# Reordering around the even layer's output projection: the ScalarE gate activation against the final-state copies, the TensorE group-norm sums against the projection's early halves, and the length of a TensorE filler before expert dispatch

A Trainium2 kernel in raw Bass, reviewed for correctness before it was run.

## The reference

~~~python
import math
import jax, jax.numpy as jnp
from jax import lax
import numpy as np
D_MODEL = 1024
BATCH = 1
SEQ = 256
DEPTH = 2
DEC_BATCH = 8
DEC_SEQ = 1
PAST_LEN = 2048
PAGE_SIZE = 128
N_EVEN = (DEPTH + 1) // 2
N_ODD = DEPTH // 2
SSD_HEAD_DIM = 64
SSD_HEADS = 16
D_SSD = SSD_HEADS * SSD_HEAD_DIM
SSD_GROUPS = 4
SSD_HEADS_PER_GROUP = SSD_HEADS // SSD_GROUPS
SSD_STATE = 128
SSD_CONV = 4
SSD_CHUNK = 128
SSD_CONV_DIM = D_SSD + 2 * SSD_GROUPS * SSD_STATE
DT_MIN = 0.001
DT_MAX = 0.1
GMLP_CHUNK = 128
GMLP_GROUPS = 8
D_GMLP = D_MODEL
GMLP_GROUP_DIM = D_GMLP // GMLP_GROUPS
IN_DIM = D_SSD + SSD_CONV_DIM + SSD_HEADS + 2 * D_GMLP
MIX_DIM = D_SSD + D_GMLP
D_CONF = D_MODEL
CONF_KERNEL = 31
D_FF = 2816
N_EXPERTS = 8
TOP_K = 2
RMS_EPS = 1e-6
LN_EPS = 1e-5
kernel_name = "hybrid_ssd_gmlp_conformer_moe_step"
def rmsnorm(x, g):
    xf = x.astype(jnp.float32)
    y = xf * lax.rsqrt(jnp.mean(xf * xf, axis=-1, keepdims=True) + RMS_EPS)
    return (y * g.astype(jnp.float32)).astype(x.dtype)
def layernorm(x, g, b):
    xf = x.astype(jnp.float32)
    mu = jnp.mean(xf, axis=-1, keepdims=True)
    var = jnp.mean(jnp.square(xf - mu), axis=-1, keepdims=True)
    y = (xf - mu) * lax.rsqrt(var + LN_EPS) * g.astype(jnp.float32) + b.astype(jnp.float32)
    return y.astype(x.dtype)
def pad_len(a, new_len):
    return jnp.pad(a, [(0, 0), (0, new_len - a.shape[1])] + [(0, 0)] * (a.ndim - 2))
def causal_dwconv(x, buf, w, b):
    xp = jnp.concatenate([buf.astype(x.dtype), x], axis=1)
    y = lax.conv_general_dilated(xp, w[:, None, :].astype(x.dtype), window_strides=(1,), padding='VALID',
                                 dimension_numbers=('NWC', 'WIO', 'NWC'), feature_group_count=x.shape[-1])
    return y + b.astype(x.dtype), xp[:, xp.shape[1] - (w.shape[0] - 1):]
def segsum(a):
    t = a.shape[-1]
    cs = jnp.cumsum(a, axis=-1)
    seg = cs[..., :, None] - cs[..., None, :]
    return jnp.where(jnp.tril(jnp.ones((t, t), dtype=bool)), seg, -jnp.inf)
def ssd_chunked(xdt, a_dt, bm, cm, init_state):
    bsz, L = xdt.shape[:2]
    t = min(L, SSD_CHUNK)
    nc = -(-L // t)
    lp = nc * t
    xc = pad_len(xdt, lp).reshape(bsz, nc, t, SSD_GROUPS, SSD_HEADS_PER_GROUP, SSD_HEAD_DIM)
    ac = pad_len(a_dt, lp).reshape(bsz, nc, t, SSD_GROUPS, SSD_HEADS_PER_GROUP).transpose(0, 3, 4, 1, 2)
    bc = pad_len(bm, lp).reshape(bsz, nc, t, SSD_GROUPS, SSD_STATE)
    cc = pad_len(cm, lp).reshape(bsz, nc, t, SSD_GROUPS, SSD_STATE)
    a_cs = jnp.cumsum(ac, axis=-1)
    decay_in = jnp.exp(segsum(ac))
    cb = jnp.einsum('bclgn,bcsgn->bcgls', cc, bc)
    y_diag = jnp.einsum('bcgls,bgrcls,bcsgrp->bclgrp', cb, decay_in, xc)
    decay_to_end = jnp.exp(a_cs[..., -1:] - a_cs)
    chunk_states = jnp.einsum('bclgn,bgrcl,bclgrp->bcgrpn', bc, decay_to_end, xc)
    chunk_states = jnp.concatenate([init_state[:, None], chunk_states], axis=1)
    a_last = jnp.pad(a_cs[..., -1], [(0, 0), (0, 0), (0, 0), (1, 0)])
    decay_chunk = jnp.exp(segsum(a_last))
    states = jnp.einsum('bgrzc,bcgrpn->bzgrpn', decay_chunk, chunk_states)
    prev_states, final_state = states[:, :-1], states[:, -1]
    y_off = jnp.einsum('bclgn,bcgrpn,bgrcl->bclgrp', cc, prev_states, jnp.exp(a_cs))
    y = (y_diag + y_off).reshape(bsz, lp, SSD_GROUPS, SSD_HEADS_PER_GROUP, SSD_HEAD_DIM)[:, :L]
    return y, final_state
def gated_group_rmsnorm(y, z, g):
    bsz, L, _ = y.shape
    yf = y.astype(jnp.float32) * jax.nn.silu(z.astype(jnp.float32))
    yg = yf.reshape(bsz, L, SSD_GROUPS, D_SSD // SSD_GROUPS)
    yg = yg * lax.rsqrt(jnp.mean(yg * yg, axis=-1, keepdims=True) + RMS_EPS)
    return (yg.reshape(bsz, L, D_SSD) * g.astype(jnp.float32)).astype(z.dtype)
def chunk_gmlp(u, v, ln_g, ln_b, w_s, b_s):
    u = jax.nn.gelu(u)
    v = layernorm(jax.nn.gelu(v), ln_g, ln_b)
    bsz, L, _ = v.shape
    t = min(L, GMLP_CHUNK)
    nc = -(-L // t)
    lp = nc * t
    vp = pad_len(v, lp).reshape(bsz, nc, t, GMLP_GROUPS, GMLP_GROUP_DIM)
    ws = jnp.where(jnp.tril(jnp.ones((t, t), dtype=bool)), w_s[:, :t, :t], 0.0).astype(v.dtype)
    mixed = jnp.einsum('gij,bcjgd->bcigd', ws, vp) + b_s[:, :t].T.astype(v.dtype)[None, None, :, :, None]
    mixed = mixed.reshape(bsz, lp, D_GMLP)[:, :L]
    return u * mixed, v
def swiglu(h, wg, wu, wd):
    return (jax.nn.silu(h @ wg) * (h @ wu)) @ wd
def moe_swiglu(h, router, wg, wu, wd):
    logits = (h @ router).astype(jnp.float32)
    top_v, top_i = lax.top_k(logits, TOP_K)
    gates = jax.nn.softmax(top_v, axis=-1)
    out = jnp.zeros_like(h)
    for e in range(N_EXPERTS):
        gate_e = jnp.sum(jnp.where(top_i == e, gates, 0.0), axis=-1)[..., None].astype(h.dtype)
        out = out + gate_e * swiglu(h, wg[e], wu[e], wd[e])
    return out
def even_mixer(h, ssm_state, conv_buf, p, i):
    bsz, L, _ = h.shape
    f32 = jnp.float32
    proj = h @ p['w_in_even'][i]
    s1 = D_SSD
    s2 = s1 + SSD_CONV_DIM
    s3 = s2 + SSD_HEADS
    s4 = s3 + D_GMLP
    z, xbc, dt_raw, u, v = jnp.split(proj, [s1, s2, s3, s4], axis=-1)
    xbc, new_buf = causal_dwconv(xbc, conv_buf, p['ssd_conv_w'][i], p['ssd_conv_b'][i])
    xbc = jax.nn.silu(xbc)
    xs, bm, cm = jnp.split(xbc, [D_SSD, D_SSD + SSD_GROUPS * SSD_STATE], axis=-1)
    xs = xs.astype(f32).reshape(bsz, L, SSD_GROUPS, SSD_HEADS_PER_GROUP, SSD_HEAD_DIM)
    bm = bm.astype(f32).reshape(bsz, L, SSD_GROUPS, SSD_STATE)
    cm = cm.astype(f32).reshape(bsz, L, SSD_GROUPS, SSD_STATE)
    dt = jax.nn.softplus(dt_raw.astype(f32) + p['ssd_dt_bias'][i].astype(f32))
    dt = dt.reshape(bsz, L, SSD_GROUPS, SSD_HEADS_PER_GROUP)
    a = -jnp.exp(p['ssd_a_log'][i].astype(f32)).reshape(SSD_GROUPS, SSD_HEADS_PER_GROUP)
    init = ssm_state.astype(f32).reshape(bsz, SSD_GROUPS, SSD_HEADS_PER_GROUP, SSD_HEAD_DIM, SSD_STATE)
    y, final = ssd_chunked(xs * dt[..., None], dt * a, bm, cm, init)
    d_skip = p['ssd_d'][i].astype(f32).reshape(SSD_GROUPS, SSD_HEADS_PER_GROUP)[:, :, None]
    y = (y + d_skip * xs).reshape(bsz, L, D_SSD)
    y = gated_group_rmsnorm(y, z, p['ssd_norm'][i])
    g_out, v_rows = chunk_gmlp(u, v, p['gmlp_ln_g'][i], p['gmlp_ln_b'][i], p['gmlp_w_s'][i], p['gmlp_b_s'][i])
    mix = jnp.concatenate([y, g_out], axis=-1) @ p['w_out_even'][i]
    new_state = final.reshape(bsz, SSD_HEADS, SSD_HEAD_DIM, SSD_STATE).astype(ssm_state.dtype)
    return mix, new_state, new_buf.astype(conv_buf.dtype), v_rows
def conformer_conv(h, conv_buf, p, i):
    a = h @ p['conf_w1'][i] + p['conf_b1'][i]
    val, gate = jnp.split(a, 2, axis=-1)
    a = val * jax.nn.sigmoid(gate)
    c, new_buf = causal_dwconv(a, conv_buf, p['conf_dw_w'][i], p['conf_dw_b'][i])
    c = jax.nn.silu(layernorm(c, p['conf_ln_g'][i], p['conf_ln_b'][i]))
    return c @ p['conf_w2'][i] + p['conf_b2'][i], new_buf.astype(conv_buf.dtype)
def trunk(x, ssm_states, ssd_bufs, conf_bufs, p):
    new_ssm, new_ssd_buf, new_conf_buf, v_rows = [], [], [], []
    for layer in range(DEPTH):
        i = layer // 2
        if layer % 2 == 0:
            mix, s, cb, vr = even_mixer(rmsnorm(x, p['norm_mix_even'][i]), ssm_states[i], ssd_bufs[i], p, i)
            new_ssm.append(s)
            new_ssd_buf.append(cb)
            v_rows.append(vr)
            x = x + mix
            x = x + swiglu(rmsnorm(x, p['norm_ffn_even'][i]), p['ffn_w_gate'][i], p['ffn_w_up'][i], p['ffn_w_down'][i])
        else:
            mix, cb = conformer_conv(rmsnorm(x, p['norm_mix_odd'][i]), conf_bufs[i], p, i)
            new_conf_buf.append(cb)
            x = x + mix
            x = x + moe_swiglu(rmsnorm(x, p['norm_ffn_odd'][i]), p['moe_router'][i], p['moe_w_gate'][i],
                               p['moe_w_up'][i], p['moe_w_down'][i])
    y = rmsnorm(x, p['final_norm'])
    return y, jnp.stack(new_ssm), jnp.stack(new_ssd_buf), jnp.stack(new_conf_buf), jnp.stack(v_rows)
def setup_inputs(seed: int = 0) -> dict:
    key = jax.random.key(seed)
    ks = iter(jax.random.split(key, 48))
    def nrm(shape, scale):
        return scale * jax.random.normal(next(ks), shape, jnp.float32)
    def gain(shape):
        return 1.0 + nrm(shape, 0.05)
    dt0 = jnp.exp(jax.random.uniform(next(ks), (N_EVEN, SSD_HEADS), jnp.float32,
                                     minval=math.log(DT_MIN), maxval=math.log(DT_MAX)))
    dt_bias = dt0 + jnp.log(-jnp.expm1(-dt0))
    a_log = jnp.log(jax.random.uniform(next(ks), (N_EVEN, SSD_HEADS), jnp.float32, minval=1.0, maxval=16.0))
    return {
        'x_prompt': nrm((BATCH, SEQ, D_MODEL), 1.0),
        'x_sample': nrm((DEC_BATCH, DEC_SEQ, D_MODEL), 1.0),
        'state_ssm': nrm((N_EVEN, DEC_BATCH, SSD_HEADS, SSD_HEAD_DIM, SSD_STATE), 0.1),
        'state_ssd_conv': nrm((N_EVEN, DEC_BATCH, SSD_CONV - 1, SSD_CONV_DIM), 1.0),
        'state_conf_conv': nrm((N_ODD, DEC_BATCH, CONF_KERNEL - 1, D_CONF), 0.5),
        'norm_mix_even': gain((N_EVEN, D_MODEL)),
        'w_in_even': nrm((N_EVEN, D_MODEL, IN_DIM), D_MODEL ** -0.5),
        'ssd_conv_w': nrm((N_EVEN, SSD_CONV, SSD_CONV_DIM), SSD_CONV ** -0.5),
        'ssd_conv_b': nrm((N_EVEN, SSD_CONV_DIM), 0.02),
        'ssd_dt_bias': dt_bias,
        'ssd_a_log': a_log,
        'ssd_d': gain((N_EVEN, SSD_HEADS)),
        'ssd_norm': gain((N_EVEN, D_SSD)),
        'gmlp_ln_g': gain((N_EVEN, D_GMLP)),
        'gmlp_ln_b': nrm((N_EVEN, D_GMLP), 0.02),
        'gmlp_w_s': nrm((N_EVEN, GMLP_GROUPS, GMLP_CHUNK, GMLP_CHUNK), GMLP_CHUNK ** -0.5),
        'gmlp_b_s': 1.0 + nrm((N_EVEN, GMLP_GROUPS, GMLP_CHUNK), 0.1),
        'w_out_even': nrm((N_EVEN, MIX_DIM, D_MODEL), MIX_DIM ** -0.5),
        'norm_ffn_even': gain((N_EVEN, D_MODEL)),
        'ffn_w_gate': nrm((N_EVEN, D_MODEL, D_FF), D_MODEL ** -0.5),
        'ffn_w_up': nrm((N_EVEN, D_MODEL, D_FF), D_MODEL ** -0.5),
        'ffn_w_down': nrm((N_EVEN, D_FF, D_MODEL), D_FF ** -0.5),
        'norm_mix_odd': gain((N_ODD, D_MODEL)),
        'conf_w1': nrm((N_ODD, D_MODEL, 2 * D_CONF), D_MODEL ** -0.5),
        'conf_b1': nrm((N_ODD, 2 * D_CONF), 0.02),
        'conf_dw_w': nrm((N_ODD, CONF_KERNEL, D_CONF), CONF_KERNEL ** -0.5),
        'conf_dw_b': nrm((N_ODD, D_CONF), 0.02),
        'conf_ln_g': gain((N_ODD, D_CONF)),
        'conf_ln_b': nrm((N_ODD, D_CONF), 0.02),
        'conf_w2': nrm((N_ODD, D_CONF, D_MODEL), D_CONF ** -0.5),
        'conf_b2': nrm((N_ODD, D_MODEL), 0.02),
        'norm_ffn_odd': gain((N_ODD, D_MODEL)),
        'moe_router': nrm((N_ODD, D_MODEL, N_EXPERTS), D_MODEL ** -0.5),
        'moe_w_gate': nrm((N_ODD, N_EXPERTS, D_MODEL, D_FF), D_MODEL ** -0.5),
        'moe_w_up': nrm((N_ODD, N_EXPERTS, D_MODEL, D_FF), D_MODEL ** -0.5),
        'moe_w_down': nrm((N_ODD, N_EXPERTS, D_FF, D_MODEL), D_FF ** -0.5),
        'final_norm': gain((D_MODEL,)),
    }
def reference(x_prompt, x_sample, state_ssm, state_ssd_conv, state_conf_conv,
              norm_mix_even, w_in_even, ssd_conv_w, ssd_conv_b, ssd_dt_bias, ssd_a_log, ssd_d, ssd_norm,
              gmlp_ln_g, gmlp_ln_b, gmlp_w_s, gmlp_b_s, w_out_even,
              norm_ffn_even, ffn_w_gate, ffn_w_up, ffn_w_down,
              norm_mix_odd, conf_w1, conf_b1, conf_dw_w, conf_dw_b, conf_ln_g, conf_ln_b, conf_w2, conf_b2,
              norm_ffn_odd, moe_router, moe_w_gate, moe_w_up, moe_w_down, final_norm):
    p = dict(norm_mix_even=norm_mix_even, w_in_even=w_in_even, ssd_conv_w=ssd_conv_w, ssd_conv_b=ssd_conv_b,
             ssd_dt_bias=ssd_dt_bias, ssd_a_log=ssd_a_log, ssd_d=ssd_d, ssd_norm=ssd_norm,
             gmlp_ln_g=gmlp_ln_g, gmlp_ln_b=gmlp_ln_b, gmlp_w_s=gmlp_w_s, gmlp_b_s=gmlp_b_s,
             w_out_even=w_out_even, norm_ffn_even=norm_ffn_even, ffn_w_gate=ffn_w_gate, ffn_w_up=ffn_w_up,
             ffn_w_down=ffn_w_down, norm_mix_odd=norm_mix_odd, conf_w1=conf_w1, conf_b1=conf_b1,
             conf_dw_w=conf_dw_w, conf_dw_b=conf_dw_b, conf_ln_g=conf_ln_g, conf_ln_b=conf_ln_b,
             conf_w2=conf_w2, conf_b2=conf_b2, norm_ffn_odd=norm_ffn_odd, moe_router=moe_router,
             moe_w_gate=moe_w_gate, moe_w_up=moe_w_up, moe_w_down=moe_w_down, final_norm=final_norm)
    bp = x_prompt.shape[0]
    ssm0 = jnp.zeros((N_EVEN, bp) + state_ssm.shape[2:], state_ssm.dtype)
    ssd_buf0 = jnp.zeros((N_EVEN, bp) + state_ssd_conv.shape[2:], state_ssd_conv.dtype)
    conf_buf0 = jnp.zeros((N_ODD, bp) + state_conf_conv.shape[2:], state_conf_conv.dtype)
    y_prompt, ssm_p, ssd_conv_p, conf_conv_p, _v_prompt = trunk(x_prompt, ssm0, ssd_buf0, conf_buf0, p)
    y_sample, ssm_s, ssd_conv_s, conf_conv_s, gmlp_v_s = trunk(x_sample, state_ssm, state_ssd_conv,
                                                               state_conf_conv, p)
    return (y_prompt, y_sample, ssm_p, ssd_conv_p, conf_conv_p, ssm_s, ssd_conv_s, conf_conv_s, gmlp_v_s)
_drawn_inputs = setup_inputs
def setup_inputs(seed=0):
    import zlib
    import numpy as np
    out = dict(_drawn_inputs(seed))
    spreads = {}
    factors = {'gmlp_ln_b': 2.799, 'conf_ln_b': 3.323}
    for name, (base, spread) in spreads.items():
        noise = np.random.default_rng([zlib.crc32(name.encode()), seed]).standard_normal(out[name].shape)
        drawn = base * np.exp(spread * noise) if base else spread * noise
        out[name] = __import__('jax').numpy.asarray(drawn.astype(out[name].dtype))
    for name, factor in factors.items():
        out[name] = (out[name] * factor).astype(out[name].dtype)
    return out
~~~

## The kernel before

This version passed the check below.

Parts that the change does not touch are left out, as marked.

~~~python
from contextlib import ExitStack
import concourse.bass as bass
from concourse import mybir
F32 = mybir.dt.float32
I32 = mybir.dt.int32
ALU = mybir.AluOpType
ACT = mybir.ActivationFunctionType
AX = mybir.AxisListType
P = 128
D = 1024
DC = D // P
TP = 256
TS = 8
T = TP + TS
BLK = 3
ROWS = (P, P, TS)
XBC = 16
HEADS = 16
HD = 64
GR = 4
NST = 128
FF = 2816
FC = FF // P
EXP = 8
FIRST_EXPERT = 0
SEQ_RANK = (0, 2, 4, 3, 5, 1, 6, 7)
SEQ_CAP = (64, 96, 64, 96, 64, 128, 64, 64)
STATIC = 7
XROUNDS = 4
SCAT = DC // 2
PIECES = 24
RING_PIECES = 12
RING_COLS = 33792
UPS = DC
DOWNS = 2 * DC
SEGS = ((0, 3), (3, 6), (6, 9), (9, 11))
WIDE = [P * (b1 - b0) for b0, b1 in SEGS]
HALF = 11 * P
CUT = 510
GATE_BANKS = {64: (0, 1, 2, 3), 96: (6, 7, 0, 1, 2, 3), P: (0, 1, 2, 6, 7, 3)}
UP_BANKS = {64: (6, 7, 0, 1), 96: (6, 7, 0, 1, 2, 3), P: (0, 1, 2, 6, 7, 3)}
FULLS = {cap: len(banks) - 1 for cap, banks in GATE_BANKS.items()}
HTK = (0, 2, 4, 1, 3, 5)
# ... lines 44 to 59 left out
EXITS = {cap: exits(cap) for cap in (64, 96, P)}
# ... lines 61 to 66 left out
TURNS = {cap: turns(cap) for cap in (64, 96, P)}
TURNS_FIRST = {64: 2, 96: 3, P: 6}
TURNS_OF_DOWN = {64: (1, 2, 3, 4), 96: (3, 4, 5, 6), P: (5, 5, 6, 8)}
# ... lines 70 to 85 left out
COLS, STARTS, LAST_OVER, PIECE_SLOT = piece_table()
EARLY = (7, 0, 1, 6, 8, 2, 3, 4, 5, 9, 10, 11)
EARLY_WAIT = {7: ("cg", 7), 1: ("taps", 4), 6: ("taps", 6), 8: ("taps", 7), 2: ("w2", 3), 4: ("w2", 7), 10: ("ht", 5)}
SLOT_SEMS = ("w_slot0", "mw1", "w_slot1", "w_small0", "w_slot2", "w_small1", "mw6", "w_slot3", "mw8", "w_small2", "mw10",
             "mw11")
KC = 31
PE_CHUNKS = (4, 5, 6, 7)
DVE_CHUNKS = (0, 1, 2, 3)
TAPS_BETWEEN = 15
MEANS_AFTER = ((), (0, 4), (1, 5), (6, 7, 2, 3))
TG = 8
CB = 32
REPL = TP + 4 * (TG - 1)
ITEMS = 1 + EXP * XROUNDS
LOADS = FF // 256
RMS_EPS = 1e-6
LN_EPS = 1e-5
NEG_BIG = -1e30
PARAMS = (("norm_mix_even", 8), ("ssd_conv_b", 16), ("ssd_norm", 8), ("gmlp_ln_g", 8), ("gmlp_ln_b", 8),
          ("norm_ffn_even", 8), ("norm_mix_odd", 8), ("conf_b1", 16), ("conf_dw_b", 8), ("conf_ln_g", 8),
          ("conf_ln_b", 8), ("conf_b2", 8), ("norm_ffn_odd", 8))
COL = {}
for _name, _n in PARAMS:
    COL[_name] = sum(n for _, n in PARAMS[:len(COL)])
PROWS = sum(n for _, n in PARAMS)
COL["ssd_conv_w"] = 128
COL["conf_dw_w"] = 256
def psum_tiles():
# ... lines 114 to 152 left out
    for i in range(9):
        if i < 8:
            add(("z", i), ("z_raw", i + 1))
            add(("cb", i), ("m_ready", i + 1))
            add(("cr", i), *((("seg_ready", 4 * i + 4),) + ((("ecs_ready", i - 3),) if i >= 4 else ())))
# ... lines 158 to 160 left out
        if i >= 1:
            add(("y", i - 1), ("y_ready", 2 * i))
    for g in range(GR):
        add(("gn", g), ("gn_read", g + 1))
    for c in range(DC):
        add(("wo", c), ("res_ready", c + 1))
# ... lines 167 to 211 left out
USES = bank_uses()
STEP4 = USES[EXP]["start"][0] - USES[EXP - 1]["start"][0]
STEP5 = USES[EXP]["start"][1] - USES[EXP - 1]["start"][1]
EXIT_BASE = [sum(len(EXITS[SEQ_CAP[k]]) for k in range(s)) for s in range(EXP)]
TURN_BASE = [sum(len(TURNS[SEQ_CAP[k]]) for k in range(s)) for s in range(EXP)]
FULL_BASE = [sum(FULLS[SEQ_CAP[k]] for k in range(s)) for s in range(EXP)]
XEXITS, XTURNS, XFULLS = len(EXITS[SEQ_CAP[STATIC]]), len(TURNS[SEQ_CAP[STATIC]]), FULLS[SEQ_CAP[STATIC]]
def build(nc, i, o):
    TILES = psum_tiles()
    NUM = {name: n for n, (name, _) in enumerate(TILES)}
    RING = 7
    ctx = ExitStack()
    with ctx:
        def sb(name, cols, dt=F32, parts=P):
            return ctx.enter_context(nc.sbuf_tensor(name, [parts, cols], dt))
        sems = {}
        def sem(name):
            if name not in sems:
                sems[name] = ctx.enter_context(nc.semaphore(name))
# ... lines 231 to 244 left out
        XT = XTt[:, :].rearrange("p (c t) -> p c t", c=DC)
        H = Ht[:, :].rearrange("p (c t) -> p c t", c=DC)
        ident = sb("ident", P)
        ones = sb("ones", P)
        par = sb("par", 512)
        iota = sb("iota", P)
# ... lines 251 to 265 left out
        GV = reg(8496, DC * T).rearrange("p (c t) -> p c t", c=DC)
# ... lines 267 to 284 left out
        Z = mix[:, 0:DC, :]
        U = mix[:, DC:XBC, :]
# ... lines 287 to 304 left out
        Cs = scr(10240, 1024).rearrange("p (s r l) -> p s r l", s=2, r=4)
        SQ1 = scr(7168, DC * T).rearrange("p (c t) -> p c t", c=DC)
        odd = scr(10240, P)[0:HEADS, :]
        dtown = scr(10368, P)[0:HEADS, :].rearrange("h (c j) -> h c j", c=DC)
# ... lines 309 to 311 left out
        bcd = nc.dram_tensor("sample_rows", [TS, 1024], F32).ap()
        BCS = [BCr[:, :, 0:512], BCr[:, :, 512:1024], scr(0, 1024).rearrange("p (s n) -> p s n", s=2),
               big[:, 24576:25600].rearrange("p (s n) -> p s n", s=2)]
        BC_OF = (0, 1, 3, 2, 0, 1, 0, 3)
        BC_FREE = {4: 1, 5: 2, 6: 5, 7: 3}
        BC_ALL = [16 * BC_OF.count(n) for n in range(4)]
        BC_COUNT = [16 * (BC_OF[:k].count(BC_OF[k]) + 1) for k in range(TS)]
        HT = reg(0, FC * T).rearrange("p (f t) -> p f t", f=FC)
        NPE = len(PE_CHUNKS)
# ... lines 321 to 331 left out
        CC = reg(CA0 + 8240, DC * T).rearrange("p (c t) -> p c t", c=DC)
# ... lines 333 to 338 left out
        spread = [nc.dram_tensor(f"spread{n}", [P, REPL + 3], F32).ap() for n in range(NPE)]
# ... lines 340 to 345 left out
        hT32 = hTt[:, HALF:HALF + 2 * WIDE[0]].rearrange("p (y b h r j) -> p y b h r j", y=2, h=2, r=2, j=32)
        accT = reg(8704, DC * T).rearrange("p (c t) -> p c t", c=DC)
        yout = both[:, 0:BLK * D].rearrange("p (k d) -> p k d", k=BLK)
        ysb = reg(11776, 1024)
# ... lines 350 to 354 left out
        L = rt[:, 0:24]
# ... lines 356 to 371 left out
        NT = EXP + EXP * XROUNDS + 2
# ... lines 373 to 389 left out
        LAST_BANK = ((1, 3), (0, 2), (7, 5))
# ... lines 391 to 398 left out
        hrows = nc.dram_tensor("hrows", [T, D], F32).ap()
        psum = [ctx.enter_context(nc.psum_tensor(f"ps{b}", [P, 512], F32)) for b in range(8)]
        STAT = psum[7]
# ... lines 402 to 410 left out
        NSM = len(small_steps)
        NBIG = len(big_steps)
        LAST_TILE = [("xbc", 4 * k + 3) for k in range(4)] + [(x, 4 * k + 3) for x in "vuz" for k in range(2)]
# ... lines 414 to 417 left out
        DMAS = {"in": 1, "out": 1, "ffn": 2, "down": 1, "conf1": 2, "conf2": 1}
        STEP = {}
# ... lines 420 to 425 left out
        REP_SEMS = [(f"w_small{n}", arrived[f"w_small{n}"]) for n in range(3)] + [(f"copied{n}", BC_ALL[n]) for n in (2, 3)]
        for n in range(3):
            arrived[f"w_small{n}"] += 64
        PIECE_SEMS = [(name, arrived.get(name, 0)) for name in SLOT_SEMS]
# ... lines 430 to 447 left out
        def _(sp):
# ... lines 449 to 472 left out
            for s in small_steps + big_steps:
# ... lines 474 to 478 left out
                elif n < NSM + 2:
                    sp.wait_ge(sem("side_stored"), 32)
                    sp.wait_ge(sem("crow_stored"), 32)
                    filled(sp, ("gn", GR - 1))
                elif n < NSM + 4:
                    filled(sp, LAST_TILE[NSM - 1])
# ... lines 485 to 582 left out
        def _(pool):
# ... lines 584 to 591 left out
            g.affine_select(out=ident[:, :], in_=ident[:, :], compare_op=ALU.not_equal, fill=1.0, base=0,
                            pattern=[[-1, P]], channel_multiplier=1).then_inc(sem("const_ready"), 1)
            g.memset(ones[:, :], 1.0).then_inc(sem("const_ready"), 1)
            then(g.memset(esel, 0.0))
            g.affine_select(out=esel.rearrange("h c (s m) -> h c s m", s=2),
# ... lines 597 to 697 left out
        def _(act):
# ... lines 699 to 703 left out
            def square(k, c, SQ):
                if k == 0:
                    act.wait_ge(sem("xT_ready"), 6)
                else:
                    act.wait_ge(sem("res_ready"), 8 * (k - 1) + c + 1)
                a.activation(SQ[:, c, :], (accT if k == 3 else XT)[:, c, :], ACT.Square).then_inc(sem("sq_ready"), 1)
            def load_root_table():
                a.activation(eps[:, 2:3], eps[:, 0:1], ACT.Sqrt)
# ... lines 712 to 728 left out
            for c in range(XBC + 2):
# ... lines 730 to 735 left out
                if c >= 2:
                    act.wait_ge(sem("conv_ready"), c - 1)
                    a.activation(xc[:, c - 2, 0:TP], xc[:, c - 2, 0:TP], ACT.Silu).then_inc(sem("xc_ready"), 1)
            act.wait_ge(sem("convs_ready"), 1)
            a.activation(xc[:, :, TP:T], xc[:, :, TP:T], ACT.Silu).then_inc(sem("xc_ready"), 1)
            act.wait_ge(sem("dt_raw"), 2)
            a.activation(dtm, dtx, ACT.Abs).then_inc(sem("dt_act"), 1)
            act.wait_ge(sem("dt_act"), 1)
            a.activation(dtm, dtm, ACT.Exp, scale=-1.0).then_inc(sem("dt_act"), 1)
            act.wait_ge(sem("dt_act"), 2)
            a.activation(dtm, dtm, ACT.Ln, bias=ones[:, 0:1]).then_inc(sem("dt_act"), 1)
            act.wait_ge(sem("dtp_loaded"), 32)
            a.activation(arep, arep, ACT.Exp).then_inc(sem("dt_act"), 1)
# ... lines 749 to 777 left out
            for k in range(DC):
                filled(act, ("u", k))
                a.activation(U[:, k, :], tile(("u", k))[:, 0:T], ACT.Gelu_apprx_tanh).then_inc(sem("u_ready"), 1)
                if k in (1, 4):
                    part = ("lnv_mean_part", "lnv_var_part")[k // 4]
                    act.wait_ge(sem("stat_full"), STATS.index(part) + 1)
                    a.activation(SQ1[:, 0, :], STAT[:, 0:T], ACT.Copy, scale=1.0 / 32).then_inc(sem("stat_read"), 1)
                if k in (1, 2, 6, 7):
                    sample_bc((1, 2, 6, 7).index(k) + 4)
                if k == 3:
                    for c in range(DC):
                        act.wait_ge(sem("gv_cent"), c + 1)
                        a.activation(SQ1[:, c, :], GV[:, c, :], ACT.Square).then_inc(sem("vsq_ready"), 1)
                if k == 4:
                    load_root_table()
                    root("lnv_var", 1)
            act.wait_ge(sem("tot_ready"), 2)
            a.activation(wend, wend, ACT.Exp).then_inc(sem("wend_ready"), 1)
            a.activation(wfin, wfin, ACT.Exp).then_inc(sem("wend_ready"), 1)
            for q in range(2):
                filled(act, ("Btok", q))
                a.activation(Btok[:, q, :], tile(("Btok", q))[:, :], ACT.Copy).then_inc(sem("btok_ready"), 1)
            for k in range(2):
                filled(act, ("vrow", k))
                a.activation(vrows[:, 512 * k:512 * (k + 1)], tile(("vrow", k))[0:TS, :], ACT.Copy).then_inc(
                    sem("vrow_ready"), 1)
            act.wait_ge(sem("vrow_ready"), 2)
            act.dma_start(o["gmlp_v"][0].rearrange("b s d -> (b s) d"), vrows).then_inc(sem("side_stored"), 16)
            for k in range(4):
                filled(act, ("vtok", k))
                a.activation(vtok[:, k // 2, 512 * (k % 2):512 * (k % 2) + 512], tile(("vtok", k))[:, :],
                             ACT.Copy).then_inc(sem("vtok_ready"), 1)
            for k in range(2):
                filled(act, ("prevT", k))
                a.activation(prevT[:, 512 * k:512 * (k + 1)], tile(("prevT", k))[:, :], ACT.Copy).then_inc(
                    sem("prevT_ready"), 1)
            for k in range(8):
                filled(act, ("z", k))
                a.activation(Z[:, k, :], tile(("z", k))[:, 0:T], ACT.Copy).then_inc(sem("z_raw"), 1)
                act.wait_ge(sem("seg_ready"), 4 * k + 4)
                a.activation(dec[:, k % 2], dec[:, k % 2], ACT.Exp).then_inc(sem("dec_ready"), 1)
                if k >= 4:
                    if k >= 6:
                        act.wait_ge(sem("cs_scaled"), k - 5)
                    a.activation(ecs[:, k % 2], tile(("cr", k))[:, :].rearrange("p (r l) -> p r l", r=4),
                                 ACT.Exp).then_inc(sem("ecs_ready"), 1)
            act.wait_ge(sem("z_raw"), 8)
            a.activation(Z, Z, ACT.Silu).then_inc(sem("z_raw"), 1)
            for k in range(2):
                filled(act, ("fst", k))
                a.activation(fsto[:, 512 * k:512 * (k + 1)], tile(("fst", k))[:, :], ACT.Copy).then_inc(
                    sem("fst_ready"), 1)
            act.wait_ge(sem("fst_ready"), 2)
            act.dma_start(o["ssm_prompt"][0, 0].rearrange("(c r) p n -> (r p) c n", r=2),
                          fsto.rearrange("p (c n) -> p c n", c=DC)).then_inc(sem("side_stored"), 16)
            load_root_table()
            for c in range(DC):
                act.wait_ge(sem("gated"), c + 1)
                a.activation(SQ1[:, c, :], Z[:, c, :], ACT.Square).then_inc(sem("gsq_ready"), 1)
            for g in range(GR):
                filled(act, ("gn", g))
                if g >= 2:
                    act.wait_ge(sem("yn_ready"), 2 * g - 2)
                a.activation((rstd, muS)[g % 2][:, :], tile(("gn", g))[:, 0:T], ACT.Sqrt, scale=1.0 / 256,
                             bias=eps[:, 0:1]).then_inc(sem("gn_read"), 1)
            for c in range(DC):
                square(1, c, SQ2)
            root("norm1", 0)
            crd = i["state_conf_conv"][0].rearrange("(s b) k d -> (b k) s d", s=2)
            for b in range(4):
                act.wait_ge(sem(f"st_stored{b}"), 32)
            act.dma_start(ccr[0:120], crd).then_inc(sem("ccr_loaded"), 16)
            for f in range(FC):
                act.wait_ge(sem("fg_scaled"), f + 1)
                a.activation(siluG[:, f % 2, :], siluG[:, f % 2, :], ACT.Silu).then_inc(sem("fg_ready"), 1)
            for k in range(4):
                filled(act, ("cbT", k))
                a.activation(ccb[:, 480 * k:480 * (k + 1)], tile(("cbT", k))[:, 0:480], ACT.Copy).then_inc(
                    sem("ccb_ready"), 1)
            load_root_table()
            for c in range(DC):
                square(2, c, SQ2)
            root("norm2", 0)
            def replicate(n):
                c = PE_CHUNKS[n]
                act.wait_ge(sem("ca_ready"), c + 1)
                if n >= 2:
                    act.wait_ge(sem(REP_SEMS[n - 2][0]), REP_SEMS[n - 2][1] + 64)
                act.dma_start(spread[n], ca[:, c, 0:REPL + 3]).then_inc(sem(f"copied{n % 2}"), 16)
            for c in range(DC):
                bcol = COL["conf_b1"] + 8 + c
                if c:
                    filled(act, ("cg", c))
                    gate_in = tile(("cg", c))[:, 0:T]
                else:
                    act.wait_ge(sem("fg_scaled"), FC + 1)
# ... lines 874 to 891 left out
            for c in range(DC):
                act.wait_ge(sem("cc_norm"), c + 1)
                gcol, bcol = COL["conf_ln_g"] + c, COL["conf_ln_b"] + c
                a.activation(CC[:, c, :], CC[:, c, :], ACT.Silu, bias=par[:, bcol:bcol + 1],
                             scale=par[:, gcol:gcol + 1]).then_inc(sem("cc_ready"), 1)
            for k in range(2):
# ... lines 898 to 922 left out
            def moe_item(s, t):
                cap = SEQ_CAP[s]
                used = PIECES * s + t * PIECES
                def silu(bank, p0, p1, r, a0, nb, q0, q1, at):
# ... lines 927 to 930 left out
                    a.activation(act_view(p0, p1, r, a0, nb, q0, q1), exit_view(GATE_BANKS[cap][bank], p0, p1, nb, q0, q1, at),
                                 ACT.Silu).then_inc(sem("moe_silu"), 1)
                def columns(n):
                    bank = TURNS[cap][n][0]
# ... lines 935 to 980 left out
        def _(dve):
# ... lines 982 to 1085 left out
            def sample_in(k):
                dve.wait_ge(sem(f"copied{BC_OF[k]}"), BC_COUNT[k])
                v.tensor_tensor(
                    t2.rearrange("p (g r n) -> p g r n", g=GR, r=2),
                    bc(BCS[BC_OF[k]][:, 0].rearrange("p (g n) -> p g n", g=GR), 2, [P, GR, 2, NST]),
                    bc(sxd[:, :, k].rearrange("p (g r) -> p g r", r=2), 3, [P, GR, 2, NST]),
                    ALU.mult).then_inc(sem("t2_ready"), 1)
                dve.wait_ge(sem("t2_ready"), k + 1)
# ... lines 1094 to 1096 left out
            def sample_out(k):
                dve.wait_ge(sem("st_new"), k + 1)
                v.tensor_tensor(
                    t3.rearrange("p (g r n) -> p g r n", g=GR, r=2),
                    bc(BCS[BC_OF[k]][:, 1].rearrange("p (g n) -> p g n", g=GR), 2, [P, GR, 2, NST]),
                    st[:, k % 4].rearrange("p (g r) n -> p g r n", r=2), ALU.mult).then_inc(sem("sy_mul"), 1)
                dve.wait_ge(sem("sy_mul"), k + 1)
# ... lines 1104 to 1192 left out
            then(v.tensor_tensor(xsm, xsm, sy, ALU.add))
            dve.wait_ge(sem("z_raw"), 9)
            dve.wait_ge(sem("y_ready"), 16)
            for c in range(DC):
                v.tensor_tensor(Z[:, c, :], Z[:, c, :], xc[:, c, :], ALU.mult).then_inc(sem("gated"), 1)
            for g in range(GR):
                dve.wait_ge(sem("gsq_ready"), 2 * g + 2)
                v.tensor_tensor(SQ1[:, 2 * g, :], SQ1[:, 2 * g, :], SQ1[:, 2 * g + 1, :], ALU.add).then_inc(
                    sem("gated"), 1)
            for g in range(GR):
                root = (rstd, muS)[g % 2]
                dve.wait_ge(sem("gn_read"), g + 1)
# ... lines 1205 to 1210 left out
            def residual(k, name, bias=None, gain=None):
                for c in range(DC):
# ... lines 1213 to 1221 left out
                    src = tile((name, c))[:, 0:T]
                    sums = accT if k == 2 else XT
                    if bias:
                        ins = v.scalar_tensor_tensor(out=sums[:, c, :], in0=src, scalar=col(bias, c), in1=XT[:, c, :],
# ... lines 1226 to 1447 left out
            def scattered(n4, n5):
                for b in range(SCAT):
                    lo, hi = accT[:, b, :], accT[:, SCAT + b, :]
                    dve.wait_ge(sem("t_full4"), n4 + (b + 1))
                    v.tensor_tensor(lo, lo, psum[4][:, 0:T], ALU.add).then_inc(sem("t_free4"), 1)
# ... lines 1453 to 1520 left out
        def _(pe):
# ... lines 1522 to 1544 left out
            def stat(name, ready, first, SQ, c, n=DC):
# ... lines 1546 to 1548 left out
                pe.wait_ge(sem(ready), first + c + 1)
                ins = mm(STAT[:, 0:T], ones[:, :], SQ[:, c, :], start=c == 0, stop=c == n - 1)
                if c == n - 1:
                    ins.then_inc(sem("stat_full"), 1)
            def stat_part(name, ready, SQ):
                pe.wait_ge(sem("stat_read"), STATS.index(name))
                for c in range(DC):
                    g = 32 * (c % 4)
                    pe.wait_ge(sem(ready), c + 1)
                    ins = mm(STAT[g:g + 32, 0:T], ones[:, 0:32], SQ[:, c, :], start=c < 4, stop=c >= 4)
                ins.then_inc(sem("stat_full"), 1)
            def stat_joined(name, part):
                pe.wait_ge(sem("stat_read"), STATS.index(name))
                mm(STAT[:, 0:T], ones[:, :], part, start=True, stop=True).then_inc(sem("stat_full"), 1)
            def keep_busy(n, src):
                for _ in range(n):
                    mm(STAT[:, 0:T], ident[:, :], src, start=True, stop=True)
            def stat_two(k):
                pe.wait_ge(sem("stat_read"), STATS.index(f"norm{k}"))
                pe.wait_ge(sem("sq_summed"), k)
                mm(STAT[:, 0:T], ones[:, :], SQ2[:, 0, :], start=True, stop=False)
                pe.wait_ge(sem("sq_ready"), 8 * k + DC)
                mm(STAT[:, 0:T], ones[:, :], SQ2[:, DC - 1, :], start=False, stop=True).then_inc(sem("stat_full"), 1)
            pe.wait_ge(sem("const_ready"), 1)
            for k in range(6):
# ... lines 1574 to 1592 left out
            for c in range(DC):
                mm(ps[:, c:c + 1], esel[:, c, :], dts[0:HEADS, 0:1], start=True, stop=True)
            done(mm(ps[:, 8:24], ones[0:1, :], row16[0:1, :], start=True, stop=True))
            pe.wait_ge(sem("const_ready"), 9)
            for k in range(2):
# ... lines 1598 to 1629 left out
            for s in range(2):
                w = weights(("in", 4112 + 512 * s)).rearrange("p (c n) -> p c n", c=DC)
                for j in range(4):
# ... lines 1633 to 1636 left out
                    for k in range(2):
                        ps = claim(("sBC", k))
                        for g in range(GR):
                            ins = tr(ps[0:TS, P * g:P * (g + 1)], xc[:, 8 + 4 * k + g, TP:T], ident[:, :])
                        done(ins)
# ... lines 1642 to 1648 left out
            for s in range(2):
                w = weights(("in", 3088 + 512 * s)).rearrange("p (c n) -> p c n", c=DC)
                for j in range(4):
# ... lines 1652 to 1654 left out
                    if s == 0 and j == 2:
                        stat_joined("lnv_mean", SQ1[:, 0, :])
                    if s == 1 and j == 0:
                        stat_part("lnv_var_part", "vsq_ready", SQ1)
                        for k in range(4):
                            q, half = k // 2, k % 2
# ... lines 1661 to 1663 left out
                            done(ins)
                        stat_joined("lnv_var", SQ1[:, 0, :])
            pe.wait_ge(sem("adt_ready"), 1)
            pe.wait_ge(sem("const_ready"), 8)
            ps = claim("cs")
            mm(ps[:, 0:32], upper[:, :], adt[:, 0:32], start=True, stop=True)
            done(mm(ps[:, 32:64], ones[:, :], adt[:, 0:32], start=True, stop=True))
            pe.wait_ge(sem("xc_ready"), XBC + 1)
            for q in range(2):
                ps = claim(("Btok", q))
                for g in range(GR):
                    ins = tr(ps[:, P * g:P * (g + 1)], xc[:, 8 + g, P * q:P * (q + 1)], ident[:, :])
                done(ins)
# ... lines 1677 to 1708 left out
                    ps = claim(("fst", k))
                    for j in range(4):
                        c = 4 * k + j
                        for q in range(2):
                            ins = mm(ps[:, P * j:P * (j + 1)], xf[:, q, P * c:P * (c + 1)],
                                     Btok[:, q, P * (c // 2):P * (c // 2 + 1)], start=q == 0, stop=q == 1)
                    done(ins)
            for k in range(9):
                if k < 8:
                    q, g = k // 4, k % 4
                    w = weights(("in", 512 * (k // 4))).rearrange("p (c n) -> p c n", c=DC)
                    project(("z", k), w, P * (k % 4), DC, H)
                    ps = claim(("cb", k))
                    done(mm(ps[:, 0:P], xc[:, 8 + g, P * q:P * (q + 1)], xc[:, 12 + g, P * q:P * (q + 1)], start=True,
                            stop=True))
                    ps = claim(("cr", k))
                    for r in range(4):
                        h = 16 * q + 4 * g + r
                        ins = mm(ps[:, P * r:P * (r + 1)], adt[:, h:h + 1].broadcast_to([P, P]), upper[:, :],
                                 start=True, stop=True)
                    done(ins)
                if k >= 1:
                    q, g = (k - 1) // 4, (k - 1) % 4
                    s = (k - 1) % 2
                    if k == 8:
                        last_states()
                    ps = claim(("y", k - 1))
                    pe.wait_ge(sem("m_ready"), k)
                    if q == 1:
                        pe.wait_ge(sem("prevT_ready"), 2)
                        pe.wait_ge(sem("cs_scaled"), g + 1)
                    for r in range(4):
                        h = 4 * g + r
                        dst = ps[HD * (r % 2):HD * (r % 2) + HD, P * (r // 2):P * (r // 2 + 1)]
                        ins = mm(dst, xdt[:, q, HD * h:HD * (h + 1)], Mt[:, s, r, :], start=True, stop=q == 0)
                        if q == 1:
                            ins = mm(dst, prevT[:, HD * h:HD * (h + 1)], Cs[:, s, r, :], start=False, stop=True)
                    done(ins)
            pe.wait_ge(sem("gout_ready"), 16)
            AHEAD = 3
            for n in range(AHEAD):
                w = weights(("out", 256 * (n // 2))).rearrange("p (c n) -> p c n", c=XBC)
                at = NUM[("wo", n)]
                for sname, value in TILES[at - RING][1]:
                    pe.wait_ge(sem(sname), value)
                for c in range(DC, XBC):
                    mm(psum[at % RING][:, 0:T], w[:, c, P * (n % 2):P * (n % 2) + P], mix[:, c, :], start=c == DC,
                       stop=False)
            for g in range(GR):
                ps = claim(("gn", g))
                pe.wait_ge(sem("gated"), DC + g + 1)
                done(mm(ps[:, 0:T], ones[:, :], SQ1[:, 2 * g, :], start=True, stop=True))
            out_w = [weights(("out", 256 * (n // 2))).rearrange("p (c n) -> p c n", c=XBC) for n in range(AHEAD)]
            ahead = [claim(("wo", n)) for n in range(AHEAD)]
            for g in range(GR):
                pe.wait_ge(sem("yn_ready"), 2 * g + 2)
                for n in range(AHEAD):
                    for c in (2 * g, 2 * g + 1):
                        ins = mm(ahead[n][:, 0:T], out_w[n][:, c, P * (n % 2):P * (n % 2) + P], mix[:, c, :],
                                 start=False, stop=c == DC - 1)
                    if g == GR - 1:
                        done(ins)
            for n in range(AHEAD, DC):
                w = weights(("out", 256 * (n // 2))).rearrange("p (c n) -> p c n", c=XBC)
                ps = claim(("wo", n))
                for c in list(range(DC, XBC)) + list(range(DC)):
                    ins = mm(ps[:, 0:T], w[:, c, P * (n % 2):P * (n % 2) + P], mix[:, c, :], start=c == DC,
                             stop=c == DC - 1)
                done(ins)
            for s in range(LOADS):
                w = weights(("ffn", s))
                for j in range(2):
                    for m, name in enumerate(("fg", "fu")):
                        project((name, 2 * s + j), w[:, 2048 * m:2048 * (m + 1)].rearrange("p (c n) -> p c n", c=DC),
                                P * j, DC, H, ("h_ready", DC) if s + j + m == 0 else None)
                        if s + j + m == 0:
                            stat_two(1)
            pe.wait_ge(sem("par_ready"), 3)
            ps = claim("wp")
            for j in range(4):
                for d in range(4):
                    taps_d = par[:, 256:512].rearrange("p (g d c) -> p g d c", g=TG, d=4)[:, :, d, DC - NPE:DC]
                    ins = mm(ps[CB * d:CB * (d + 1), TG * NPE * j:TG * NPE * (j + 1)], ident[:, CB * j:CB * (j + 1)],
                             taps_d, start=True, stop=True)
            done(ins)
            pe.wait_ge(sem("ccr_loaded"), 16)
            for k in range(4):
                ps = claim(("cbT", k))
                for j in range(4):
                    c, half = 2 * k + j // 2, j % 2
                    ins = tr(ps[:, 120 * j:120 * (j + 1)], ccr[0:120, half, P * c:P * (c + 1)], ident[0:120, 0:120])
                done(ins)
# ... lines 1801 to 1814 left out
            MEAN_ORDER = sum(MEANS_AFTER, ())
            def means(chunks):
                for c in chunks:
# ... lines 1818 to 1821 left out
                    if c == MEAN_ORDER[0]:
                        pe.wait_ge(sem("stat_read"), STATS.index("lnc_mean"))
                        pe.wait_ge(sem("cc_samples"), DC)
                    ins = mm(STAT[:, 0:T], ones[:, :], CC[:, c, :], start=c == MEAN_ORDER[0],
                             stop=c == MEAN_ORDER[-1])
                    if c == MEAN_ORDER[-1]:
# ... lines 1828 to 1845 left out
            pe.wait_ge(sem("stat_read"), STATS.index("lnc_var") + 1)
            keep_busy(6, XT[:, 0, :])
            wr = wrt[:, :].rearrange("p (c n) -> p c n", c=DC)
            lg = tile("lg")
# ... lines 1850 to 1861 left out
                return ins
            for s in range(2):
                w = weights(("conf2", s))[:, 0:4096].rearrange("p (c n) -> p c n", c=DC)
                for j in range(4):
                    project(("w2", 4 * s + j), w, P * j, DC, CC, ("cc_ready", 0) if s + j == 0 else None)
                    for c in range(3) if 4 * s + j == 3 else range(4 * s + j - 1, 4 * s + j) if 4 * s + j > 3 else ():
                        logits(c)
            def turn_rows(name, m, k, src):
                ps = claim((name, m))
                n = ROWS[k // 2]
                for j in range(4):
                    c = 4 * (k % 2) + j
                    ins = tr(ps[0:n, P * j:P * (j + 1)], src[:, c, P * (k // 2):P * (k // 2) + n], ident[:, :])
                done(ins)
            turn_rows("ht", 0, HTK[0], H)
            stat_two(3)
            ins = logits(DC - 1)
            assert claim("lg") is lg
            done(ins)
            for m in range(1, 3):
                turn_rows("ht", m, HTK[m], H)
            pe.wait_ge(sem("stat_read"), len(STATS))
            ps = claim("rtok")
            for k in range(BLK):
                n = ROWS[k]
                ins = mm(ps[0:n, k:k + 1], rstd[0:1, P * k:P * k + n], ones[0:1, 0:1], start=True, stop=True)
            done(ins)
            keep_busy(1, accT[:, 0, :])
            for m in range(3, 6):
                turn_rows("ht", m, HTK[m], H)
            pe.wait_ge(sem("mask_ready"), 1)
            ps = claim("pos")
            for k in range(BLK):
                mm(ps[:, 8 * k:8 * k + 8], supper[:, :], mask[:, 8 * k:8 * k + 8], start=True, stop=k == 0)
                for b in range(k):
                    mm(ps[:, 8 * k:8 * k + 8], ones[:, :], mask[:, 8 * b:8 * b + 8], start=False, stop=b == k - 1)
            for b in range(BLK):
                ins = mm(ps[:, 24:32], ones[:, :], mask[:, 8 * b:8 * b + 8], start=b == 0, stop=b == BLK - 1)
            done(ins)
            assert turn[0] == len(TILES)
            keep_busy(1, accT[:, 0, :])
            def gather(cap, value):
                pe.wait_ge(sem("sel_ready"), value)
                for b in range(BLK):
                    for half in range(2):
                        ins = mm(STAT[64 * half:64 * half + cap, :], Sel[:, b, 0:cap],
                                 htok[:, b, 512 * half:512 * (half + 1)], start=b == 0, stop=b == BLK - 1)
                ins.then_inc(sem("first_full"), 1)
            def turn_first(cap):
                for half in range(2):
                    pe.wait_ge(sem(("first_lo", "first_hi")[half]), 1)
                    rows = slice(64 * half, 64 * half + cap)
                    for c in range(4):
                        ins = tr(psum[4 + half][:, cap * c:cap * (c + 1)], first[rows, P * c:P * (c + 1)],
                                 ident[rows, rows])
                    ins.then_inc(sem(f"t_full{4 + half}"), 1)
            def turn_rows_in(cap, value, n4, n5, looped):
                pe.wait_ge(sem("rows_loaded"), value)
                for half, n in enumerate((n4, n5)):
                    pe.wait_ge(sem(f"t_free{4 + half}"), n)
                    for c in range(4):
                        d = 4 * half + c
                        out, rows = psum[4 + half][:, cap * c:cap * (c + 1)], xrow[0:cap, P * d:P * (d + 1)]
                        if looped:
                            ins = mm(out, rows, ident[0:cap, 0:cap], start=True, stop=True)
                        else:
                            ins = tr(out, rows, ident[0:cap, 0:cap])
                    ins.then_inc(sem(f"t_full{4 + half}"), 1)
            def turn_gates(value, n4, n5=None, rows=None):
                pe.wait_ge(sem("t_free4"), n4)
                if rows is None or rows[1]:
                    pe.wait_ge(sem("selg_ready"), value)
                    for b in range(BLK):
                        ins = tr(psum[4][:, P * b:P * (b + 1)], SelG[:, b, :], ident[:, :])
                if rows:
                    cap, _, chosen = rows
                    pe.wait_ge(sem("sel_ready"), chosen)
                    for b in range(BLK):
                        ins = mm(psum[4][0:cap, BLK * P:BLK * P + 1], Sel[:, b, 0:cap], tokid[:, b:b + 1],
                                 start=b == 0, stop=b == BLK - 1)
                ins.then_inc(sem("t_full4"), 1)
# ... lines 1943 to 1974 left out
            def sum_rows(k, h):
                n = ROWS[k]
                for j in range(4):
                    mm(psum[LAST_BANK[k][h]][0:n, P * j:P * (j + 1)], accT[:, 4 * h + j, P * k:P * k + n], ident[:, :],
                       start=j == 0, stop=False)
            def mark_sums(opened):
                for b, n in ((0, P), (1, P), (2, P), (3, P), (7, TS)):
                    mm(psum[b][0:n, 0:1], ones[0:1, 0:n], ones[0:1, 0:1], start=opened, stop=not opened)
            def moe_item(s, t):
                cap = SEQ_CAP[s]
# ... lines 1985 to 2149 left out
STATS = ("norm0", "lnv_mean_part", "lnv_mean", "lnv_var_part", "lnv_var", "norm1", "norm2", "lnc_mean", "lnc_var", "norm3")
_INS = ['x_prompt', 'x_sample', 'state_ssm', 'state_ssd_conv', 'state_conf_conv', 'norm_mix_even', 'w_in_even',
# ... lines 2152 to 2155 left out
_OUTS = [("y_prompt", (1, TP, D)), ("y_sample", (TS, 1, D)), ("ssm_prompt", (1, 1, HEADS, HD, NST)),
# ... lines 2157 to 2159 left out
def kernel(**inputs):
# ... lines 2161 to 2166 left out
    for name in _INS:
        a = _np.ascontiguousarray(inputs[name])
        arrays[f"in_{name}_dram"] = a
        ins[name] = nc.dram_tensor(f"in_{name}_dram", a.shape, _mybir.dt.from_np(a.dtype), kind="ExternalInput").ap()
    for name, shape in _OUTS:
        outs[name] = nc.dram_tensor(f"out_{name}_dram", shape, _mybir.dt.float32, kind="ExternalOutput").ap()
# ... lines 2173 to 2176 left out
~~~

## The change

TensorE starts the first output projections early in PSUM banks that the final-state tiles `fst` have just left, so ScalarE now copies those tiles out and issues the state store before it runs the large Silu over `Z`. The four group-norm sums go into a helper that runs after two early projections instead of three. Their roots can then start sooner, and the third early projection fills TensorE's wait for them. Three filler matmuls instead of one keep the array active before the first expert's gather.

~~~diff
--- before.py
+++ after.py
@@ -820,17 +820,17 @@
                     if k >= 6:
                         act.wait_ge(sem("cs_scaled"), k - 5)
                     a.activation(ecs[:, k % 2], tile(("cr", k))[:, :].rearrange("p (r l) -> p r l", r=4),
                                  ACT.Exp).then_inc(sem("ecs_ready"), 1)
-            act.wait_ge(sem("z_raw"), 8)
-            a.activation(Z, Z, ACT.Silu).then_inc(sem("z_raw"), 1)
             for k in range(2):
                 filled(act, ("fst", k))
                 a.activation(fsto[:, 512 * k:512 * (k + 1)], tile(("fst", k))[:, :], ACT.Copy).then_inc(
                     sem("fst_ready"), 1)
             act.wait_ge(sem("fst_ready"), 2)
             act.dma_start(o["ssm_prompt"][0, 0].rearrange("(c r) p n -> (r p) c n", r=2),
                           fsto.rearrange("p (c n) -> p c n", c=DC)).then_inc(sem("side_stored"), 16)
+            act.wait_ge(sem("z_raw"), 8)
+            a.activation(Z, Z, ACT.Silu).then_inc(sem("z_raw"), 1)
             load_root_table()
             for c in range(DC):
                 act.wait_ge(sem("gated"), c + 1)
                 a.activation(SQ1[:, c, :], Z[:, c, :], ACT.Square).then_inc(sem("gsq_ready"), 1)
@@ -1745,20 +1745,23 @@
                             ins = mm(dst, prevT[:, HD * h:HD * (h + 1)], Cs[:, s, r, :], start=False, stop=True)
                     done(ins)
             pe.wait_ge(sem("gout_ready"), 16)
             AHEAD = 3
+            def group_sums():
+                for g in range(GR):
+                    ps = claim(("gn", g))
+                    pe.wait_ge(sem("gated"), DC + g + 1)
+                    done(mm(ps[:, 0:T], ones[:, :], SQ1[:, 2 * g, :], start=True, stop=True))
             for n in range(AHEAD):
                 w = weights(("out", 256 * (n // 2))).rearrange("p (c n) -> p c n", c=XBC)
                 at = NUM[("wo", n)]
                 for sname, value in TILES[at - RING][1]:
                     pe.wait_ge(sem(sname), value)
                 for c in range(DC, XBC):
                     mm(psum[at % RING][:, 0:T], w[:, c, P * (n % 2):P * (n % 2) + P], mix[:, c, :], start=c == DC,
                        stop=False)
-            for g in range(GR):
-                ps = claim(("gn", g))
-                pe.wait_ge(sem("gated"), DC + g + 1)
-                done(mm(ps[:, 0:T], ones[:, :], SQ1[:, 2 * g, :], start=True, stop=True))
+                if n == AHEAD - 2:
+                    group_sums()
             out_w = [weights(("out", 256 * (n // 2))).rearrange("p (c n) -> p c n", c=XBC) for n in range(AHEAD)]
             ahead = [claim(("wo", n)) for n in range(AHEAD)]
             for g in range(GR):
                 pe.wait_ge(sem("yn_ready"), 2 * g + 2)
@@ -1898,9 +1901,9 @@
             for b in range(BLK):
                 ins = mm(ps[:, 24:32], ones[:, :], mask[:, 8 * b:8 * b + 8], start=b == 0, stop=b == BLK - 1)
             done(ins)
             assert turn[0] == len(TILES)
-            keep_busy(1, accT[:, 0, :])
+            keep_busy(3, accT[:, 0, :])
             def gather(cap, value):
                 pe.wait_ge(sem("sel_ready"), value)
                 for b in range(BLK):
                     for half in range(2):
~~~

## The check

The check is the build for the chip, then a run in the instruction-level simulator with its race detector on. The run must end, and the outputs must be finite and agree with the reference within bounds. The ways it can end:

A. it passes
B. a data race: two accesses to the same memory (SBUF, PSUM or DRAM) that nothing orders, a PSUM bank conflict among them
C. a semaphore race: a wait that different increments can meet, or an increment or clear that is not ordered with a wait and can change what the wait sees
D. deadlock or hang: instructions wait on each other for ever, whether the build finds the cycle, the simulator stops, or the run times out
E. NaN or inf turns up in an output or on the way
F. wrong values: finite, but they differ from the reference by more than the check allows
G. a read of memory that was never written or still holds another tile's data, or an access out of bounds
H. the build refuses the kernel: no space, an operand or instruction that the hardware rules do not allow, or a check of the builder such as low-precision accumulation
I. the chip stops the program with an error

## The review, before the run

**PSUM ring.** There are seven ring banks, and a tile waits for the release of the tile seven places earlier. From the issue order, the tail of the list is z7, cb7, cr7, y6, fst0, fst1, y7, gn0..gn3, wo0, wo1, wo2.
- gn0..gn3 take the banks of z7, cb7, cr7 and y6. They wait for `z_raw` 8, `m_ready` 8, `seg_ready` 32 with `ecs_ready` 4, and `y_ready` 14.
- wo0..wo2 take the banks of fst0, fst1 and y7. The hand-written loop over `TILES[at - RING][1]` still waits for them.
- These seven consecutive tiles occupy seven different banks. The open accumulations of wo0 and wo1 therefore survive the `start=True` of the sums. The Trainium skill's PSUM page limits that clear to the written bank and quadrants.

**Claim and fill order.** The early halves write `psum[at % RING]` without claiming. The claims still run gn0..gn3 and then wo0..wo2, and `done` fires in the same sequence. Any count behind `filled` keeps its meaning.

**Deadlock through ScalarE.** `z_raw` 9 now comes after fst1 is filled.
- TensorE issues `last_states()` at k = 8, before y7. Its claims need `m_ready` 7, `seg_ready` 28 and `ecs_ready` 3, all produced before the moved Silu.
- The visible consumer of `z_raw` 9 is VectorE, just before `dve.wait_ge(sem("y_ready"), 16)`. VectorE work for the final states must already precede that point, because y7 follows them on TensorE.
- Only a hidden GPSIMD or TensorE wait on `z_raw` 9 ahead of the final states could close a cycle. Nothing shown suggests one.

**Deadlock through TensorE.** gn waits for `gated` 9..12. That needs the Silu, `y_ready` 16 and `gsq_ready`, and none of these needs wo2. ScalarE's third root needs `yn_ready` 2, which follows from gn0 alone. The ("out", 256) weights appear to be a small-slot load freed by an earlier z tile, so they do not sit behind the gn3 wait.

**Ordering lost by the Silu move.** `fst_ready` and `side_stored` no longer imply that the Silu has finished. wo0 and wo1 use `fst_ready` only for their banks and read `mix` chunks 8..15, not `Z`. Readers of `Z` go through `z_raw` 9, `gated` or `yn_ready`. The old `z_raw` 8 wait was ScalarE on its own copies, so the `fsto` writes lose no cross-engine edge. The store still follows `fst_ready` 2.

**Ordering lost by the earlier sums.** This place deserves the least trust. SP starts the first two big loads after `side_stored` 32, `crow_stored` 32 and `filled(sp, ("gn", GR - 1))`. Formerly gn3 filled also implied that the early half of wo2 had finished; now it does not.
- That half reads the upper chunks of `mix` and the second output weight block. Both are read again after gn3 in either version: the block by wo2's second half and wo3, `mix` by wo3..wo7. A load overlapping either would already have raced.
- The `y_ready` 16 edge, formerly direct through wo2, now reaches gn3 through VectorE's wait before `gated`.
- `SQ1` is last read by gn3 itself, so its protection is unchanged.

**Roots.** The `rstd` and `muS` writes follow gn filled. The `yn_ready` guard for g ≥ 2 is unchanged.

**Filler.** `keep_busy(3, accT[:, 0, :])` repeats a read and a bank 7 write that already happened once here. `stat_read` reached `len(STATS)` earlier, so bank 7 has no pending reader. `gather` restarts each half with `start=b == 0` on the same engine. The later `scattered` writer of `accT` waits for `t_full4`, signalled after these matmuls.

**Counts and numerics.** `z_raw` still reaches 9, `fst_ready` 2, `side_stored` 32 and `gated` 12. No arithmetic, shape or dtype changes, and no new buffer is read.

A 92%, B 3%, C 1%, D 2.5%, E 0.3%, F 0.5%, G 0.3%, H 0.3%, I 0.1%.

Forecast: A

## The result

The version passed the check.

## An earlier try

An earlier version of this change deadlocked:

~~~text
DeadlockException: Deadlock detected!
simulate(): machine quiescent with 63 timeline(s) still parked — deadlock:
  core 0 I-105: parked on SemWait { wait: SyncWait { sync_type: semaphore, id: 158, ant_name: Some("psum_full"), wait_mode: sem_ge_imm, wait_value: Some(116), wait_reg: None }, receive_overhead_ns: 0 }
  core 0 I-1101: parked on SemWait { wait: SyncWait { sync_type: semaphore, id: 158, ant_name: Some("psum_full"), wait_mode: sem_ge_imm, wait_value: Some(111), wait_reg: None }, receive_overhead_ns: 8 }
  core 0 I-1103: parked on DeviceAcquire { device: Engine { engine: Activation, component: WAIT_STAGE }, role: OTHER, parts: DeviceParts { mask: 65535, mode: 0 } }
  core 0 I-1105: parked on DeviceAcquire { device: Engine { engine: Activation, component: WAIT_STAGE }, role: OTHER, parts: DeviceParts { mask: 65535, mode: 0 } }
  core 0 I-2128: parked on SemWait { wait: SyncWait { sync_type: semaphore, id: 127, ant_name: Some("gn_read"), wait_mode: sem_ge_imm, wait_value: Some(1), wait_reg: None }, receive_overhead_ns: 7 }
  core 0 I-2130: parked on DeviceAcquire { device: Engine { engine: DVE, component: WAIT_STAGE }, role: OTHER, parts: DeviceParts { mask: 65535, mode: 0 } }
[cut]
~~~

From that version to this one:

~~~diff
--- before.py
+++ after.py
@@ -1739,31 +1739,34 @@
                         pe.wait_ge(sem("cs_scaled"), g + 1)
                     for r in range(4):
                         h = 4 * g + r
                         dst = ps[HD * (r % 2):HD * (r % 2) + HD, P * (r // 2):P * (r // 2 + 1)]
                         ins = mm(dst, xdt[:, q, HD * h:HD * (h + 1)], Mt[:, s, r, :], start=True, stop=q == 0)
                         if q == 1:
                             ins = mm(dst, prevT[:, HD * h:HD * (h + 1)], Cs[:, s, r, :], start=False, stop=True)
                     done(ins)
             pe.wait_ge(sem("gout_ready"), 16)
-            AHEAD = 4
+            AHEAD = 3
+            def group_sums():
+                for g in range(GR):
+                    ps = claim(("gn", g))
+                    pe.wait_ge(sem("gated"), DC + g + 1)
+                    done(mm(ps[:, 0:T], ones[:, :], SQ1[:, 2 * g, :], start=True, stop=True))
             for n in range(AHEAD):
                 w = weights(("out", 256 * (n // 2))).rearrange("p (c n) -> p c n", c=XBC)
                 at = NUM[("wo", n)]
                 for sname, value in TILES[at - RING][1]:
                     pe.wait_ge(sem(sname), value)
                 for c in range(DC, XBC):
                     mm(psum[at % RING][:, 0:T], w[:, c, P * (n % 2):P * (n % 2) + P], mix[:, c, :], start=c == DC,
                        stop=False)
-            for g in range(GR):
-                ps = claim(("gn", g))
-                pe.wait_ge(sem("gated"), DC + g + 1)
-                done(mm(ps[:, 0:T], ones[:, :], SQ1[:, 2 * g, :], start=True, stop=True))
+                if n == AHEAD - 2:
+                    group_sums()
             out_w = [weights(("out", 256 * (n // 2))).rearrange("p (c n) -> p c n", c=XBC) for n in range(AHEAD)]
             ahead = [claim(("wo", n)) for n in range(AHEAD)]
             for g in range(GR):
                 pe.wait_ge(sem("yn_ready"), 2 * g + 2)
                 for n in range(AHEAD):
                     for c in (2 * g, 2 * g + 1):
                         ins = mm(ahead[n][:, 0:T], out_w[n][:, c, P * (n % 2):P * (n % 2) + P], mix[:, c, :],
                                  start=False, stop=c == DC - 1)
                     if g == GR - 1:
~~~

## Which parts matter

Each of these was run through the same check:

- the change without its part at lines 824 to 825 (from `act.wait_ge(sem("z_raw"), 8)`) of the kernel before: failed with a data race ("RaceCondition: Single-core race (core 0) / READ(both) without proper synchronization with prior op WRITE(both) which is DVE instruction #265, but this READ is only synchronized with DVE instructions through #256. / Prior Instruction I-2113 : DVE TensorTensor wait:S[y_ready]>=16 out=[dt.float32@both_set+48832:[[53056, 128], [1, 264]]] in=[dt.float32@both_set+48832:[[53056, 128], [1, 264]], dt.float32@both_set+36528:[[53056, 128], [1, 264]]] op=AluOpType.mult  update:S[gated]++1")
- the change without its part at lines 833 to 833 (from `load_root_table()`) of the kernel before: deadlocked ("DeadlockException: Deadlock detected! / simulate(): machine quiescent with 31 timeline(s) still parked — deadlock: /   core 0 I-105: parked on SemWait { wait: SyncWait { sync_type: semaphore, id: 158, ant_name: Some("psum_full"), wait_mode: sem_ge_imm, wait_value: Some(116), wait_reg: None }, receive_overhead_ns: 0 }")

## Why

**How far ahead the projections may run.** The ring has seven banks. Counting back through the issue order printed in the review, wo0, wo1 and wo2 sit seven tiles after fst0, fst1 and y7. The loop `for sname, value in TILES[at - RING][1]` therefore waits for the releases of those three tiles: `y_ready` 16 for y7 and, for the fst tiles, whose release line is left out, presumably `fst_ready`. `y_ready` reaches 16 without gn0: VectorE's own `dve.wait_ge(sem("y_ready"), 16)` stands before the `gated` products that feed the group sums.

The next tile, wo3, sits seven after gn0, whose release is `add(("gn", g), ("gn_read", g + 1))`. The earlier try had `AHEAD = 4` with the sums still behind the loop, and it deadlocked. In TensorE's code order the wait of trip n = 3 for `gn_read` 1 came first and the gn0 matmul after it. ScalarE raises `gn_read` only after `filled(act, ("gn", g))`, so each side held what the other needed.

The message agrees. A timeline just ahead of parked Activation ones waits for `psum_full` 111, which fits gn0. A timeline next to a parked DVE one waits for `gn_read` 1, which fits `dve.wait_ge(sem("gn_read"), g + 1)` at g = 0. TensorE's own line falls in the cut part, so its place is deduced from the code.

This version sets `AHEAD = 3` and calls `group_sums()` after n = 1. The cycle does not remain: no early half waits for a gn tile, and the sums wait for nothing that wo2 produces. Keeping four while calling the sums before wo3 would let this particular wait be met, but that was not run.

**Open accumulations across the sums.** wo0 and wo1 hold partial sums while gn0..gn3 run with `start=True`. The seven tiles gn0..wo2 occupy seven different banks, so no clear touches an open group. Claims still run gn0..gn3 and then wo0..wo2, so the meaning of each `psum_full` count is unchanged.

**The Silu move.** The deletion and the insertion are one move, and the two runs with a part left out show that each needs the other.
- With the old Silu kept, there are two. The first raises `z_raw` to 9, which releases VectorE. Its product into `Z` (I-2113, which waits for `y_ready` 16 and updates `gated`) then has nothing ordering it with the second Silu's read of `Z`. The detector reported a race on that write; the printed part does not name the reader, and the second Silu fits.
- With the new Silu left out, there is none. `z_raw` stops at 8, and VectorE's `dve.wait_ge(sem("z_raw"), 9)` is never met, which fits the deadlock reported.

With exactly one Silu, the copies of `Z` precede it through `z_raw` 8, and every product follows it through `z_raw` 9. The fst copies now in front of it wait for matmuls that TensorE issues before y7. The passing run shows that nothing on the way to fst needs `z_raw` 9.

**Weights and reloads.** SP's `filled(sp, ("gn", GR - 1))` no longer implies that wo2's early half is finished. In the old order too, the weight block of that half is read later by wo2's second half and by wo3, and its `mix` chunks by wo3 to wo7; the exact weight columns are not read again. The race detector found nothing.

**Filler.** The two extra `keep_busy` matmuls read `accT` and write bank 7, as the first did. `gather` follows on the same engine with `start=b == 0`.

**Not settled.** The group-sum move and the filler were not removed one at a time. The step table that places the output weights is left out, so their freedom from overlap rests on the pass.

## On a chip

The pass says nothing about whether the new order is faster, or whether three filler matmuls keep the array's clock up; no timing is shown. The Trainium skill's TensorE page describes a clock gate driven by recent activity in a free-running window, so that benefit would have to be measured on a chip.

## The review in hindsight

The forecast was right. The step that decided it was the ring count: "wo0..wo2 take the banks of fst0, fst1 and y7". With "none of these needs wo2" it shows that no early half waits for a group-norm tile, which is the cycle that stopped the earlier try. The review also placed the consumer of `z_raw` 9 correctly, and both runs with half of the Silu move missing confirm that this count is the pivot.

The review stopped its ring count at wo2, which was enough for the forecast. One more step, wo3 over gn0 with `gn_read` 1, would have shown that three is the largest lookahead that avoids this cycle with the sums after the loop. That limit belongs to the old placement: here `n == AHEAD - 2` would put the sums before wo3 if the constant were four.

The place named as least trustworthy, SP's gn3 edge, held. Its argument that the same weight block and `mix` chunks are read later in either version is right for whole blocks, though the exact weight columns of wo2's early half are not read again. The remark about the second output weight block was properly hedged, since the table behind it is left out.

## What to carry to other kernels

When accumulations are opened early in a ring of PSUM banks, count back one ring length from each tile opened, and place its release in code order against the waiting engine's own later work. If that release depends on an instruction the same engine issues further down, the lookahead is too deep for that order. When an in-place activation is moved, check that it runs exactly once: a second copy can race with the consumers that the first one's semaphore released, and a missing copy can leave them waiting for ever.
